# A change to a kernel

A Trainium2 kernel in raw Bass. Each change is traced through the code before it is run; then its result is given, and at the end why.

## The inputs

From the reference program:

~~~python
D_MODEL = 1024
BATCH = 1
SEQ = 512
DEPTH = 2
CHUNK = 64
N_META = 16
Q_BLOCK = 128
EPS = 1e-5
N_A_LAYERS = DEPTH // 2
N_B_LAYERS = DEPTH - N_A_LAYERS
DIFF_HEAD_DIM = 64
DIFF_HEADS = D_MODEL // (2 * DIFF_HEAD_DIM)
DIFF_V_DIM = 2 * DIFF_HEAD_DIM
ROPE_THETA = 500000.0
ROT_DIM = DIFF_HEAD_DIM // 4
MLA_HEADS = D_MODEL // 64
MLA_NOPE = 64
MLA_ROPE = 32
MLA_V = 64
Q_LORA = 3 * D_MODEL // 8
KV_LORA = D_MODEL // 4
MLA_ROPE_THETA = 10000.0
D_FF = 128 * ((8 * D_MODEL // 3 + 127) // 128)
CONV_W = 3
DEPTH_2 = 1
CONV_WIDTH = D_MODEL
CONV_K = 3
HEAD_DIM = 64
N_Q_HEADS = 8
N_KV_HEADS = 2
GQA_GROUP = N_Q_HEADS // N_KV_HEADS
WINDOW = 128
BLOCK = WINDOW
ROPE_THETA_2 = 10000.0
Q_WIDTH = N_Q_HEADS * HEAD_DIM
KV_WIDTH = N_KV_HEADS * HEAD_DIM
D_FF_2 = 2816
FFN_CONV_K = 3
IN_SIZES = (CONV_WIDTH, CONV_WIDTH, CONV_WIDTH, Q_WIDTH, KV_WIDTH, KV_WIDTH, D_MODEL, D_MODEL)
IN_WIDTH = sum(IN_SIZES)
IN_SPLITS = tuple(int(c) for c in np.cumsum(IN_SIZES)[:-1])
def setup_inputs(seed=0):
    out = dict(first_inputs(seed))
    for name, value in second_inputs(seed + 1).items():
        if name != "x":
            out[name + "_2"] = value
    return out
def setup_inputs(seed=0):
    import zlib
    import numpy as np
    out = dict(_drawn_inputs(seed))
    spreads = {}
    factors = {'kv_norm': 8.0,
     'kv_a_norm': 8.0,
     'b_attn_norm': 8.0,
     'b_q_a_norm': 8.0,
     'ffn_conv_b': 7.058,
     'norm_mix_w_2': 2.924,
     'b_attn_out_2': 44.136,
     'sinks_2': 43.346,
     'norm_ffn_w_2': 13.546,
     'ffn_conv_b_2': 18.775,
     'norm_final_w_2': 8.3,
     'b_in_2': 3.637}
    for name, (base, spread) in spreads.items():
        noise = np.random.default_rng([zlib.crc32(name.encode()), seed]).standard_normal(out[name].shape)
        drawn = base * np.exp(spread * noise) if base else spread * noise
        out[name] = __import__('jax').numpy.asarray(drawn.astype(out[name].dtype))
    for name, factor in factors.items():
        out[name] = (out[name] * factor).astype(out[name].dtype)
    return out
~~~

## The kernel

This version passes the check below. Parts that the changes do not touch are left out, as marked.

~~~python
from collections import namedtuple
from contextlib import ExitStack
import numpy as np
import concourse.bass as bass
from concourse import mybir
F32 = mybir.dt.float32
F32R = mybir.dt.float32r
I32 = mybir.dt.int32
ALU = mybir.AluOpType
ACT = mybir.ActivationFunctionType
AX = mybir.AxisListType
P = 128
D = 1024
KD = D // P
META = 16
SEQ = 512
T1 = META + SEQ
T2 = SEQ
T3 = SEQ + 4
CH = T1 // 2
# ... lines 21 to 98 left out
def ring(j):
    return (j + 2 * len([d for d in DOWNS.values() if d.j < j])) % 4
def chunk_slot(d, p, c):
    return (2 * ring(d.j) + 7 * p + c) % 8
def after_down(j):
    return j - KD in [d.j for d in DOWNS.values()]
# ... lines 105 to 141 left out
UNIT_COLS = (528, 400, 272, 144, 128)
HEAD_KEYS = 512 - UNIT_COLS[1]
# ... lines 144 to 162 left out
def wait(eng, semaphore, value):
    if not isinstance(value, int) or value > 0:
        eng.wait_ge(semaphore, value)
def program(nc, x_t, stream, params, positions, out):
    tabs_dram = nc.inline_tensor(rotary_tables(), "rotary_tables").ap()
    consts_dram = nc.inline_tensor(shape_constants(), "shape_constants").ap()
    with ExitStack() as ctx:
# ... lines 170 to 185 left out
        small = sb("small", [P, 128])
# ... lines 187 to 228 left out
        prob_b = [carve(n) for n in UNIT_COLS[:4]] + prob_b
# ... lines 230 to 248 left out
                                                    offset=form_at + n * 4 * 12 * (T1 // 2))
                            for n, part in enumerate(("hi", "lo"))]
        w_flat = w_raw[:, :, :].rearrange("p a n -> p (a n)")
        chunks_hi = w_hi[:, :, :].rearrange("p a (b n) -> p (a b) n", b=2)
        chunks_lo = w_lo[:, :, :].rearrange("p a (b n) -> p (a b) n", b=2)
        at[0] = 0
        y_val = carve(2 * T2).rearrange("p (a t) -> p a t", a=2)
        cc_val = carve(T2)
        cx_val = carve(T2)
        cb_val = carve(T2)
        mix_pad = carve(T2 + 2)
        mix_conv = carve(T2)
        mix_val = carve(T2)
        merged = (mix_val, mix_conv)
        o2 = carve(4 * T2).rearrange("p (g t) -> p g t", g=4)
        at_gates = at[0]
        k2 = carve(2 * T2).rearrange("p (g t) -> p g t", g=2)
        q2 = carve(4 * T2).rearrange("p (g t) -> p g t", g=4)
        vt2 = carve(T2)
        v2 = carve(T2).rearrange("p (b n) -> p b n", b=4)
        prob2 = carve(4 * 256).rearrange("p (i k) -> p i k", i=4)
        pt2 = carve(2 * 512).rearrange("p (b n) -> p b n", b=2)
        cos2 = carve(T2)
        sin2 = carve(T2)
        at_tables2 = at[0]
        swapped2 = carve(T2)
        at[0] = at_gates
        gates = carve(2 * KD * T2).rearrange("p (g t) -> p g t", g=2 * KD)
        at[0] = at_tables2
        ang, turns, red, pos_f = [carve(T2) for _ in range(4)]
        pos_i = turns.bitcast(I32)
# ... lines 280 to 286 stand in the diff
        lam_dot = small[:, 26:28]
        lam_exp = small[:, 28:30]
        sub_gain = small[:, 32:33]
        eps = small[:, 33:34]
        gain_c = small[:, 72:80]
        max2 = small[:, 40:44]
        neg2 = small[:, 44:48]
        sink_arg = small[:, 48:52]
        sink_exp = small[:, 52:56]
        sum2 = small[:, 56:60]
        den2 = small[:, 60:64]
        rec2 = small[:, 64:68]
        acc2 = o2[:, 0, :]
        sq2 = o2[:, 1:3, :]
        mean2 = sq[:, 0, 0:T2]
        r2 = sq[:, 1, 0:T2]
        r_c = acc[:, 0:T2]
        ps = ctx.enter_context(nc.psum_tensor("ps", [P, 8, 512], F32))
        flat = ps[:, :, :].rearrange("p b c -> p (b c)")
        x_loaded = [sem(f"x_loaded{i}") for i in range(4)]
        par_loaded = sem("par_loaded")
        cst_loaded = sem("cst_loaded")
        tab_loaded = sem("tab_loaded")
        tab2_loaded = sem("tab2_loaded")
        pos_loaded = sem("pos_loaded")
        raw_loaded = [sem(f"raw_loaded{i}") for i in range(4)]
        hi_ready = sem("hi_ready")
        lo_ready = sem("lo_ready")
        first_hi_done = sem("first_hi_done")
        first_lo_done = sem("first_lo_done")
        half_done = sem("half_done")
# ... lines 318 to 360 left out
        s_done = sem("s_done")
        corner_set = sem("corner_set")
        max_done = sem("max_done")
        exp_done = sem("exp_done")
# ... lines 365 to 417 left out
        form_hi_done = sem("form_hi_done")
        form_ready = sem("form_ready")
        u_copied = sem("u_copied")
        post_step = sem("post_step")
        WHOLE = KD // 2
        HALF = T2 // 2
        HALVES_OF_T = (slice(0, HALF), slice(HALF, T2))
        def last_root(n):
            return ps[:, 7 - 2 * n, 0:HALF]
        def token_half(n):
            return slice(META + n * HALF, META + (n + 1) * HALF)
        def part_result(m, n):
            if n:
                return ps[:, (2 * (m % 2), 2 * (m % 2), 1, 3)[m - WHOLE], (0, 0, HALF, HALF)[m - WHOLE]:][:, 0:HALF]
            return ps[:, (1, 3, 4, 5)[m - WHOLE], 0:HALF]
        def first_bank(hd, p):
            return p % 2 + (2 if isinstance(hd, int) and hd == 0 and p // 2 == 1 else 0)
        def chunks(T):
            return [(0, 0, T2)] if T == T2 else [(0, 0, T // 2), (1, T // 2, T // 2)]
        def result(j, T):
            b = 2 * (j % 2)
            return ps[:, b, 0:T2] if T == T2 else ps[:, b:b + 2, 0:T // 2]
        def cut(ap, T):
            return ap if T == T2 else ap.rearrange("p (c n) -> p c n", c=2)
        def tok(T):
            return slice(T1 - T, T1)
        def pcol(name, i=0):
            return par[:, PAR[name] + i:PAR[name] + i + 1]
        UNITS = 5
        def unit(idx):
            t = 4 - idx
# ... lines 449 to 455 stand in the diff
            return prob[:, slot // 2, slot % 2, :]
        def scores_b(idx):
            at_ = (3 * 512 - HEAD_KEYS, 2 * 512, 4 * 512, 4 * 512 + 272, 4 * 512 + 416)[idx]
            t, nq, _ = unit(idx)
            return flat[0:nq, at_:at_ + META + P * t]
        def transposed_b(idx):
            at_ = (5 * 512, 7 * 512, 5 * 512, 6 * 512, 5 * 512 + 384)[idx]
            return flat[:, at_:at_ + P * (5 - idx)]
        def output_b(h, idx):
            rows = slice(64 * (idx % 2), 64 * (idx % 2) + 64)
            nq = unit(idx)[1]
            bank = (3, 3, 2, 2, 2)[idx] if h + 1 < HEADS_B else (4, 4, 7, 7, 7)[idx]
            return ps[rows, bank, 0:P] if idx < 4 else ps[rows, bank, P:P + nq]
        def group_end(idx):
            return 2 if idx < 2 else 5
        def column_b(h, idx):
            return 5 * (h % 2) + idx
        def rows_b(h):
            return slice(64 * (h % 2), 64 * (h % 2) + 64)
        def rope_rows_b(h):
            return slice(0, ROPE) if h % 2 else slice(NOPE, QB)
        def piece_end(piece):
            if closes_half(piece):
                return half_done, J_P + half_of(piece) + 1
            n = PIECES.index(piece)
            return piece_done, len([p for p in PIECES[:n + 1] if not closes_half(p)])
        def pieces_until(kind, n):
            return PIECES.index((kind, n)) + 1
        def used_at(d, p, c):
            if c == C_A22:
# ... lines 486 to 551 left out
        def _(pool):
# ... lines 553 to 567 left out
            def lo_chunk(d, p, c):
# ... lines 569 to 571 left out
                src, slot = chunk_source(d, p, c), chunk_slot(d, p, c)
                for n in range(0, CHUNK, CHUNK // 2):
                    cols = slice(n, n + CHUNK // 2)
                    last = nc.gpsimd.tensor_tensor(chunks_lo[:, slot, cols], src[:, cols],
                                                   chunks_hi[:, slot, cols].bitcast(F32), ALU.subtract)
                last.then_inc(*((lo_ready, 2) if c == C_A22 else (chunk_lo, 1)))
            def first_lo_part():
                for n in range(LO_CUTS):
                    if n == 0:
                        pool.wait_ge(first_hi_done, 1)
                    elif n == LO_CUTS // 2:
# ... lines 583 to 593 left out
            for d in DOWNS.values():
# ... lines 595 to 612 left out
        def _(pe):
# ... lines 614 to 694 left out
            def product(d, p, c, q0=0, q1=4):
# ... lines 696 to 712 left out
                out_ap, slot = ps[:, bank, 0:d.T // 2], chunk_slot(d, p, c)
                for q in range(q0, q1):
# ... lines 715 to 720 left out
                    wh, wl = chunks_hi[:, slot, q * P:q * P + P], chunks_lo[:, slot, q * P:q * P + P]
# ... lines 722 to 734 left out
            def ffn(j, tl, x0, g0, T, norm, Tn=None, layer=0):
                Tn = Tn or T
                for n, g in enumerate(GROUPS):
# ... lines 738 to 742 left out
                    elif norm == N_F2 and n == len(GROUPS) - 1:
# ... lines 744 to 754 left out
            def last_tiles(j, tl, blocks):
                for n in range(2):
                    for m in range(WHOLE, KD):
                        if n == 0:
                            pe.wait_ge(lo_ready, j + m + 1)
                        elif m < WHOLE + 2:
# ... lines 761 to 809 left out
            def piece_a(hd, p, summed=None):
# ... lines 811 to 815 left out
                    pe.wait_ge(chunk_taken, 6 * hd + p - 1)
                if p == 0 and summed is not None:
                    pe.wait_ge(ln_done, N_SUB + summed + 1)
                for k in range(KD):
                    b = KD * m + k
                    if not c and (k == 0 or b % 6 == 0):
                        pe.wait_ge(lo_ready, J_A + 4 * hd + b // 6 + 1)
                    last = passes(ps[:, bank, 0:CH], J_A + b // 6, b % 6, x_hi, x_lo, k,
                                  slice(c * CH, c * CH + CH), k == 0, k == KD - 1)
                    if c and (b % 6 == 5):
                        last.then_inc(half_done, 1)
                if p < 5:
                    last.then_inc(chunk_done, 1)
            def raise_clock():
                for _ in range(15):
                    nc.tensor.matmul(ps[:, 5, 0:P], ones[:, :], ones[:, :], start=True, stop=True)
            def first_keys(k):
                if k < 6:
                    pe.wait_ge(*((first_lo_done, k // 2 + 1) if k < 2 * (LO_CUTS - 1) else (lo_ready, J_A + 1)))
                else:
                    pe.wait_ge(lo_ready, J_A + 2)
                pe.wait_ge(x_ready, X_A + k + 1)
                for c in range(2):
                    last = passes(ps[:, c, 0:CH], J_A + k // 6, k % 6, x_hi, x_lo, k,
                                  slice(c * CH, c * CH + CH), k == 0, k == KD - 1)
                    if k == KD - 1:
                        last.then_inc(chunk_done, 1)
                if k == 5:
                    pe.wait_ge(lo_ready, J_A + 1)
                    last.then_inc(half_done, 1)
            def scores(hd, turn, idx):
# ... lines 847 to 853 stand in the diff
                    q = q_buf[rows, turn % 2, q0:q0 + P]
                    nk = META + P * t
                    for k0, k1 in ((0, nk),) if idx else ((0, CH), (CH, nk)):
                        last = nc.tensor.matmul(flat[:, b + k0:b + k1], q, k_buf[rows, turn % 2, k0:k1],
                                                start=True, stop=True)
                last.then_inc(s_done, 1)
            def transposes(hd, turn, idx):
                t, nq, _ = unit(idx)
                u = 5 * hd + idx
                pb = prob_of(prob_slot(turn, idx))
                pe.wait_ge(a_ready, u + 1)
                wait(pe, pt_ready, u)
                if idx == 0:
                    pe.wait_ge(v_ready, hd + 1)
                    wait(pe, o_taken, u)
                for b in range(t):
                    last = nc.tensor.transpose(ps[:, 6, b * P:b * P + nq],
                                               pb[0:nq, META + b * P:META + b * P + P], ident[0:nq, 0:nq])
                bank, c = (6, t * P) if t < 4 else (7, 0)
                last = nc.tensor.transpose(ps[:, bank, c:c + P], pb[:, 0:P], ident)
                last.then_inc(t_done, 1)
            def values(hd, turn, idx):
                t, nq, _ = unit(idx)
                u = 5 * hd + idx
                up, par_ = (turn + idx) % 2, turn % 2
                pe.wait_ge(pt_ready, u + 1)
                wait(pe, o_taken, u)
                o = ps[:, 7, P:P + nq]
                for b in range(t):
                    nc.tensor.matmul(o, v_tok[:, par_, b * P:b * P + P], pt[:, up, b * P:b * P + nq],
                                     start=b == 0, stop=False)
                nc.tensor.matmul(o, v_meta[:, par_, 0:P], pt_meta[:, up, 0:nq],
                                 start=t == 0, stop=True).then_inc(pv_done, 1)
            def value_transposes(hd, par_):
# ... lines 888 to 890 left out
                for b in range(4):
                    nc.tensor.transpose(ps[:, 6, b * P:b * P + P], vt_buf[:, META + b * P:META + b * P + P], ident)
                nc.tensor.transpose(ps[:, 7, 0:P], vt_buf[:, 0:P], ident).then_inc(vt_done, 1)
            def value_group(n):
                b, c = divmod(n, 2)
                t0, nt = (META + P * b, P) if b < 4 else (0, META)
# ... lines 897 to 907 left out
            def piece_b(piece):
# ... lines 909 to 913 left out
                for c in range(2):
                    for k in range(n):
                        last = passes(ps[:, c, 0:CH], j, b0 + k, x_hi, x_lo, k0 + k, slice(c * CH, c * CH + CH),
                                      k == 0, k == n - 1)
                last.then_inc(piece_end(piece)[0], 1)
            def scores_of_b(h, idx):
# ... lines 920 to 930 left out
                for k0, k1 in ((HEAD_KEYS, META + P * t), (0, HEAD_KEYS)) if idx == 0 else ((0, META + P * t),):
# ... lines 932 to 936 left out
            def transposes_b(h, idx):
# ... lines 938 to 940 left out
                for b in range(t):
                    nc.tensor.transpose(dst[:, b * P:b * P + P], pb[:, META + b * P:META + b * P + P], ident)
# ... lines 943 to 958 left out
            def head_b(h):
# ... lines 960 to 964 left out
                    fills = [lambda: output_blocks(0, 0, 0, 5)]
                elif h == HEADS_B - 2:
                    fills = [lambda: output_blocks(0, 1, 0, 6)]
                elif not more:
                    fills = [lambda: (output_blocks(0, 0, 5), output_blocks(0, 1, 6)), lambda: output_blocks(1, 0, 0, 6)]
                fills += [None] * (2 - len(fills))
                transposes_b(h, 0), transposes_b(h, 1)
                if more:
                    scores_of_b(h + 1, 0), scores_of_b(h + 1, 1)
                else:
                    pe.wait_ge(o_taken_b, 5 * h)
                if fills[0]:
                    fills[0]()
                if more:
                    for idx in range(2, 5):
                        scores_of_b(h + 1, idx)
                for idx in range(2, 5):
                    transposes_b(h, idx)
                values_of_b(h, 0, 1).then_inc(pv_done_b, 2)
                if fills[1]:
                    fills[1]()
                values_of_b(h, 2, 3)
                values_of_b(h, 4).then_inc(pv_done_b, 3)
                if not more:
                    output_blocks(1, 1, 0, 6)
            def sub_sum(n, par_, bank0=0, pieces=0):
                pe.wait_ge(r_ready, N_SUB + n)
                norm_sum(SQ[N_SUB] + n + 1, T1, sq[:, par_, :], sq_ready, bank0, pieces)
            def wo_blocks(m, n, b0, b1):
                pair_blocks(J_WO, TL_WO, m, n, KD, g_hi, g_lo, T1, (g_ready, G_WO), b0, b1)
# ... lines 995 to 1004 stand in the diff
                    step(values, idx)
                    if idx == 3:
                        piece_a(hd + 1, 4)
                if sums:
                    sub_sum(hd - 1, 1 - par_, 0, 6 * hd + 11)
# ... lines 1010 to 1025 stand in the diff
                transposes(hd, par_, 4)
                wo_blocks(0, 0, 6, 7), wo_blocks(0, 1, 6, 7)
                values(hd, par_, 4)
                pe.wait_ge(exp_done, 5 * HEADS_A)
                pe.wait_ge(r_ready, N_SUB + HEADS_A - 1)
                wo_blocks(1, 0, 0, 3)
                sub_sum(HEADS_A - 1, 1, 4)
                wo_blocks(1, 0, 3, 6), wo_blocks(1, 1, 0, 6)
            pe.wait_ge(consts_set, 1)
            raise_clock()
            first_sum(0), first_sum(1)
            first_keys(0), first_keys(1)
            for k in range(2, 6):
                first_sum(k)
            first_keys(2), first_keys(3)
            first_sum(6), first_sum(7)
            for k in range(4, KD):
                first_keys(k)
            for p in range(2, 5):
                piece_a(0, p)
            scores(0, 0, 0)
            piece_a(0, 5)
            pe.wait_ge(blocks_clear, 1)
            pe.wait_ge(cst_loaded, 16)
            value_transposes(0, 0)
            head_a(0, 0, sums=False, before=False)
            head_a(1, 1, before=False)
            with pe.Fori(0, (HEADS_A - 4) // 2) as i:
                for n in range(2):
                    head_a(2 * i + 2 + n, n)
            head_a(HEADS_A - 2, 0)
# ... lines 1057 to 1149 left out
        def _(dve):
# ... lines 1151 to 1195 left out
            def last_residual2(j):
# ... lines 1197 to 1211 left out
                for m in range(WHOLE):
                    dve.wait_ge(half_done, j + m + 1)
                    V.tensor_tensor(h[:, m, META:T1], result(j + m, T2), h[:, m, META:T1], ALU.add).then_inc(tile_taken, 1)
# ... lines 1215 to 1230 left out
            def weight_sum(d, p, c):
# ... lines 1232 to 1240 left out
                elif c == C_S2:
                    dve.wait_ge(sum_step, steps + 1)
                    V.tensor_tensor(s2, a11, s1, ALU.subtract).then_inc(sum_step, 1)
                elif c == C_S4:
# ... lines 1245 to 1252 left out
            def sum_low(d, p, c):
                slot = chunk_slot(d, p, c)
                dve.wait_ge(*hi_at(d, p, c))
                V.tensor_tensor(chunks_lo[:, slot, :], chunk_source(d, p, c), chunks_hi[:, slot, :].bitcast(F32),
# ... lines 1257 to 1358 left out
            def last_residual1(j, tl, T):
# ... lines 1360 to 1367 left out
                for m in range(KD):
# ... lines 1369 to 1374 left out
                    V.scalar_tensor_tensor(x_lo[:, m, 0:T2], h[:, m, META:T1], gain_c[:, m:m + 1],
# ... lines 1376 to 1395 left out
            def ffn(j, tl, layer, g0, T, norm, norm_next, gain=None, x0=0, Tn=None):
# ... lines 1397 to 1399 left out
                for n, g in enumerate(GROUPS):
# ... lines 1401 to 1415 left out
                    elif layer == 1:
# ... lines 1417 to 1428 left out
                    elif n < len(GROUPS) - 1:
                        residual(j, tl, Tn)
                    elif layer == 1:
                        dve.wait_ge(tab2_made, 2)
                        V.tensor_scalar(sin2, sin2, cst[:, 3 * P + 1:3 * P + 2], None, ALU.mult).then_inc(ang_step, 1)
                        last_residual1(j, tl, Tn)
                    else:
                        residual(j, tl, T, norm_next, gain, x0)
                    j, tl = j + KD, tl + KD
            def rotate(rows, cols, dst, steps):
                V.tensor_tensor(swapped[rows, cols], swapped[rows, cols], sin_r[rows, cols], ALU.mult).then_inc(rot_step, 1)
                dve.wait_ge(rot_step, steps + 1)
                V.tensor_tensor(dst, dst, swapped[rows, cols], ALU.add).then_inc(qk_ready, 1)
            def piece_a(hd, par_, p):
                m, c = divmod(p, 2)
                cols = slice(c * CH, c * CH + CH)
                if p < 5:
                    dve.wait_ge(chunk_done, 5 * hd + p + 1)
                else:
                    dve.wait_ge(half_done, J_A + 4 * hd + 4)
                src = ps[:, first_bank(hd, p), 0:CH]
                if m == 2:
                    V.tensor_tensor(vt_buf[:, cols], src, r[:, cols], ALU.mult).then_inc(chunk_taken, 1)
                    return
                dst = (k_buf, q_buf)[m]
                if not c:
                    wait(dve, qk_ready, 2 * hd + m)
                V.tensor_tensor(dst[:, par_, cols], src, cos_r[:, cols], ALU.mult).then_inc(rot_step, 1)
                V.stream_shuffle(swapped[:, cols], src, SWAP8).then_inc(chunk_taken, 1)
                if c:
                    dve.wait_ge(chunk_taken, 6 * hd + p + 1)
                    dve.wait_ge(rot_step, 6 * hd + 3 * m + 2)
# ... lines 1461 to 1474 stand in the diff
                u, slot, nk = 5 * hd + idx, prob_slot(turn, idx), META + P * t
                dve.wait_ge(exp_done, u + 1)
                rec = recips[0:nq, slot:slot + 2]
                V.reciprocal(rec, sums[0:nq, slot:slot + 2]).then_inc(comb_step, 1)
                dve.wait_ge(comb_step, 3 * u + 1)
                p0, p1 = prob_of(slot)[0:nq, 0:nk], prob_of(slot + 1)[0:nq, 0:nk]
                V.tensor_scalar(rec[:, 1:2], rec[:, 1:2], neg_lam[0:nq, :], None, ALU.mult).then_inc(comb_step, 1)
                dve.wait_ge(comb_step, 3 * u + 2)
                V.tensor_scalar(p1, p1, rec[:, 1:2], None, ALU.mult).then_inc(comb_step, 1)
                dve.wait_ge(comb_step, 3 * u + 3)
                V.scalar_tensor_tensor(p0, p0, rec[:, 0:1], p1, ALU.mult, ALU.add).then_inc(a_ready, 1)
            def take_output(hd, turn, idx):
                t, nq, q0 = unit(idx)
                dve.wait_ge(pv_done, 5 * hd + idx + 1)
                V.tensor_copy(o_buf[:, hd, q0:q0 + nq], ps[:, 7, P:P + nq]).then_inc(o_taken, 1)
            def maximum_b(h, idx):
                t, nq, _ = unit(idx)
                s, c = scores_b(idx), column_b(h, idx)
                dve.wait_ge(s_done_b, 5 * h + group_end(idx))
                if t:
                    V.memset(s[0:64, META + P * t - 64:], NEG).then_inc(corner_set_b, 1)
                    dve.wait_ge(corner_set_b, 4 * h + idx + 1)
                V.tensor_reduce(neg_max_b[0:nq, c:c + 1], s, AX.X, ALU.max, negate=True).then_inc(max_done_b, 1)
            def scale_b(h, units):
                c = column_b(h, units[0])
                dve.wait_ge(exp_done_b, 5 * h + units[-1] + 1)
                V.reciprocal(recips_b[:, c:c + len(units)], sums_b[:, c:c + len(units)]).then_inc(rec_done_b, 1)
                dve.wait_ge(rec_done_b, 2 * h + (2 if units[0] else 1))
                for idx in units:
                    t, nq, _ = unit(idx)
                    p, c = prob_b[idx][0:nq, 0:META + P * t], column_b(h, idx)
# ... lines 1506 to 1513 left out
            def rotate_begin(g):
                src = ps[:, 0:2, 0:CH]
# ... lines 1516 to 1524 left out
                V.tensor_tensor(rot_b, rot_b, swapped[:, :], ALU.add).then_inc(rope_summed, 1)
            def head_b(h):
                more = h + 1 < HEADS_B
                if h:
                    for idx in range(2, 5):
                        take_output_b(h - 1, idx)
                scale_b(h, (2, 3, 4))
                if more:
                    maximum_b(h + 1, 0), maximum_b(h + 1, 1)
                if h % 4 == 2 and h + 2 < HEADS_B:
                    rotate_end((h + 2) // 4)
                if h % 2 and 2 < h < HEADS_B - 1:
                    output_parts((h - 3) // 2)
                if h == HEADS_B - 2:
                    output_parts(PAIRS - 2)
                if more:
                    scale_b(h + 1, (0, 1))
                    for idx in range(2, 5):
                        maximum_b(h + 1, idx)
                take_output_b(h, 0), take_output_b(h, 1)
                if h % 4 == 1 and h + 3 < HEADS_B:
                    rotate_begin((h + 3) // 4)
            def sub_scale(n):
                dve.wait_ge(r_ready, N_SUB + n + 1)
                V.scalar_tensor_tensor(o_buf[:, n, :], o_buf[:, n, :], sub_gain, acc[:, :],
                                       ALU.mult, ALU.mult).then_inc(sub_step, 1)
            def sub_hi(n):
                dve.wait_ge(sub_step, n + 1)
                V.tensor_copy(g_hi[:, n, :], o_buf[:, n, :]).then_inc(gh_done, 1)
            def sub_lo(n):
                dve.wait_ge(gh_done, G_WO + n + 1)
# ... lines 1556 to 1563 stand in the diff
                    piece_a(hd + 1, 1 - par_, idx)
                    take_output(hd, par_, idx)
                piece_a(hd + 1, 1 - par_, 4)
                maximum(hd + 1, 1 - par_, 0)
                piece_a(hd + 1, 1 - par_, 5)
                take_output(hd, par_, 4)
# ... lines 1570 to 1587 stand in the diff
                sub_lo(hd - 1)
                take_output(hd, par_, 3), take_output(hd, par_, 4)
                dve.wait_ge(o_taken, 5 * HEADS_A)
                sub_scale(hd), sub_hi(hd), sub_lo(hd)
            V.memset(ones[:, :], 1.0)
            V.memset(eps, EPS).then_inc(consts_set, 1)
            V.memset(acc[:, :], 0.0).then_inc(acc_step, 1)
            dve.wait_ge(par_loaded, 16)
            V.tensor_tensor(gain_c, par[:, PAR["final_norm"]:PAR["final_norm"] + KD],
                            par[:, PAR["norm_mix"]:PAR["norm_mix"] + KD], ALU.mult).then_inc(gain_c_made, 1)
            dve.wait_ge(gain_c_made, 1)
            for m in range(4):
                dve.wait_ge(x_loaded[m // 2], 16)
                scaled_operand(m, "a_attn_norm", X_A, T1)
            for m in range(4, KD):
                dve.wait_ge(xh_done, X_A + m + 1)
                V.scalar_tensor_tensor(x_lo[:, m, :], h[:, m, :], pcol("a_attn_norm", m), x_hi[:, m, :].bitcast(F32),
                                       ALU.mult, ALU.subtract).then_inc(x_ready, 1)
            lam = par[:, PAR["lam"]:PAR["lam"] + 256].rearrange("p (a b d) -> p a b d", a=2, b=2)
            prod = swapped[:, 0:128].rearrange("p (a d) -> p a d", a=2)
            V.tensor_tensor(prod, lam[:, :, 0, :], lam[:, :, 1, :], ALU.mult).then_inc(lam_step, 1)
            dve.wait_ge(lam_step, 1)
            V.tensor_reduce(lam_dot, prod, AX.X, ALU.add).then_inc(lam_step, 1)
            V.tensor_scalar(sub_gain, pcol("a_sub"), 1.0 - LAM_INIT, None, ALU.mult).then_inc(lam_step, 1)
            dve.wait_ge(tab_loaded, 32)
            dve.wait_ge(r_ready, N_A + 1)
            V.tensor_tensor(cos_r, cos_t, r[:, :], ALU.mult).then_inc(tabs_made, 1)
            V.tensor_tensor(sin_r, sin_t, r[:, :], ALU.mult).then_inc(tabs_made, 1)
            dve.wait_ge(tabs_made, 2)
            dve.wait_ge(lam_step, 3)
            for p in range(5):
# ... lines 1619 to 1622 left out
            maximum(0, 0, 0)
# ... lines 1624 to 1689 left out
            for buf in (k_b, q_b):
                for slot in (1, 3):
                    V.memset(buf[ROPE:NOPE, slot, :], 0.0)
# ... lines 1693 to 1761 left out
            def window_scores(u):
# ... lines 1763 to 1766 left out
                s = flat[:, 2048:3072].rearrange("p (i k) -> p i k", i=4)[:, :, k0:]
# ... lines 1768 to 1770 left out
                V.tensor_reduce(max2, prob2[:, :, k0:], AX.X, ALU.max).then_inc(max2_step, 1)
# ... lines 1772 to 1794 left out
            for m in range(TILES_C + 1):
# ... lines 1796 to 1807 left out
                if 2 <= m < 2 + KD:
                    hm = h[:, m - 2, META:T1]
# ... lines 1810 to 1848 left out
        def _(act):
# ... lines 1850 to 1906 left out
            def inverse_rms(norm, features, T, dst, bank0=6, mean=None):
# ... lines 1908 to 1913 left out
                A.activation(cut(dst[:, 0:T], T), src, ACT.Ln, bias=eps, scale=1.0 / features).then_inc(ln_done, 1)
                act.wait_ge(ln_done, norm + 1)
                A.activation(dst[:, 0:T], dst[:, 0:T], ACT.Exp, scale=-0.5).then_inc(r_ready, 1)
            def residual(j, tl, T, norm=None):
# ... lines 1918 to 1924 left out
                else:
                    for m in range(WHOLE):
                        hi_part(j + m + 3)
                        square(h[:, m, tok(T)], m, SQ[norm], (tile_taken, tl + m + 1), (acc_step, ACC[norm] + m), T)
                        if m < 2:
                            A.activation(h[:, m, META:T1], h[:, m, META:T1], ACT.Copy,
# ... lines 1931 to 1943 left out
            def last_rms(n):
                cols = HALVES_OF_T[n]
                act.wait_ge(ss_ready, N_FIN2 + 1 + n)
                A.activation(r[:, cols], ps[:, 6, cols], ACT.Ln, bias=eps, scale=1.0 / D).then_inc(ln_done, 1)
# ... lines 1948 to 1950 left out
            def last_residual1(j, tl):
                for m in range(KD):
                    hi_part(j + m + 3)
                    act.wait_ge(tile_taken, tl + m + 1)
                    A.activation(x_hi[:, m, 0:T2], h[:, m, META:T1], ACT.Copy, scale=gain_c[:, m:m + 1]
                                 ).then_inc(xh_done, 1)
                    act.wait_ge(acc_step, ACC[N_FIN1] + max(2 * m, 2))
                    hm = h[:, m, META:T1]
                    A.activation(sq[:, m % 2, 0:T2], hm, ACT.Square).then_inc(sq_ready, 1)
                    A.activation(sq2[:, m % 2, :], hm, ACT.Square, scale=pcol("final_norm", m)).then_inc(sq_ready, 1)
            def ffn(j, tl, layer, T, norm, norm_next, Tn=None):
                f, pair0, Tn = 0, FF * layer, Tn or T
                for n, g in enumerate(GROUPS):
# ... lines 1964 to 1967 left out
                    def convolved(q, i=0, between=None):
# ... lines 1969 to 1971 left out
                        A.activation(conv[:, 0:Tn], a_pad[:, T - Tn:T], ACT.Identity,
                                     bias=par[:, bass.ds(b + 2 * i, 1)],
# ... lines 1974 to 1979 left out
                    with act.Fori(0, g // 2 - (1 if d else 0)) as i:
                        for q in range(2):
                            hi_part(j + 2 * q + 3, i)
                            convolved(q, i)
                            hi_part(j + 2 * q + 4, i)
                    if d:
                        hi_part(d.j - 1)
                        convolved(g - 2)
                        hi_chunk(d, 0, C_A11), hi_chunk(d, 0, C_S1)
                        hi_chunk(d, 0, C_S2), hi_chunk(d, 0, C_A12)
                        convolved(g - 1, 0, lambda: (hi_chunk(d, 0, C_S3), hi_chunk(d, 0, C_S4)))
                    j, tl, f = j + 2 * g, tl + 2 * g, f + g
                    if layer == 0 and n == len(GROUPS) - 1:
                        act.wait_ge(half_done, DOWNS[0, 1].j + KD)
                        act.dma_start(cos_t, tabs_dram[2]).then_inc(tab2_loaded, 16)
                        act.dma_start(sin_t, tabs_dram[3]).then_inc(tab2_loaded, 16)
                    if layer == 1 and n == len(GROUPS) - 1:
                        act.wait_ge(half_done, DOWNS[1, 1].j + KD)
                        act.wait_ge(ang_step, 18)
                        A.activation(sin2, red, ACT.Sin).then_inc(tab2_made, 1)
                        A.activation(cos2, pos_f, ACT.Sin).then_inc(tab2_made, 1)
                    if n == len(GROUPS) - 1:
                        log_exp_tables()
                    if d:
                        down(d, pair0 + f + layer + 1)
                    elif layer == 1 and n == len(GROUPS) - 1:
                        last_residual1(j, tl)
                    else:
                        residual(j, tl, Tn, norm_next if n == len(GROUPS) - 1 else None)
                    j, tl = j + KD, tl + KD
# ... lines 2010 to 2021 stand in the diff
                u, up = 5 * hd + idx, (turn + idx) % 2
                act.wait_ge(t_done, u + 1)
                wait(act, pv_done, u - 1)
                if t:
                    A.activation(pt[:, up, 0:t * P], ps[:, 6, 0:t * P], ACT.Copy)
                bank, c = (6, t * P) if t < 4 else (7, 0)
                A.activation(pt_meta[0:META, up, 0:nq], ps[0:META, bank, c:c + nq], ACT.Copy).then_inc(pt_ready, 1)
            def take_values(hd, par_):
                act.wait_ge(vt_done, hd + 1)
                A.activation(v_tok[:, par_, :], ps[:, 6, :], ACT.Copy)
                A.activation(v_meta[0:META, par_, :], ps[0:META, 7, 0:P], ACT.Copy).then_inc(v_ready, 1)
            def sub_square(n, par_):
                square(o_buf[:, n, :], par_, 0, (o_taken, 5 * n + 5), (ss_ready, N_SUB + n - 1), T1)
            def sub_rms(n, bank0=0):
                wait(act, sub_step, n)
                inverse_rms(N_SUB + n, P, T1, acc, bank0)
            def head_a(hd, par_, j, i=0):
                sums = not isinstance(hd, int) or hd
                for idx in range(5):
                    if idx == 4:
                        take_transposed(hd, par_, idx)
                        exps(hd + 1, 1 - par_, 0)
                    else:
                        exps(hd, par_, idx + 1)
                        take_transposed(hd, par_, idx)
                    if sums and idx == 0:
                        sub_square(hd - 1, 1 - par_)
                    if idx != 1:
                        hi_part(j + 3 + (0, None, 1, 2, 3)[idx], i, 8)
                take_values(hd + 1, 1 - par_)
                if isinstance(hd, int) and hd == HEADS_A - 2:
                    sub_square(hd, par_)
                if sums:
# ... lines 2055 to 2064 left out
            def take_group(n):
                b, c = divmod(n, 2)
                nt = P if b < 4 else META
# ... lines 2068 to 2072 left out
            def take_piece(piece):
# ... lines 2074 to 2077 left out
                for h in (2 * p, 2 * p + 1):
                    last = A.activation(cut(buf[rows_b(h), h % 4, :], T1), ps[rows_b(h), 0:2, 0:CH], ACT.Copy,
# ... lines 2080 to 2086 left out
            def exps_b(h, idx):
# ... lines 2088 to 2091 left out
                A.activation(prob_b[idx][0:nq, 0:s.shape[1]], s, ACT.Exp, bias=neg_max_b[0:nq, c:c + 1],
                             accum_out=sums_b[0:nq, c:c + 1]).then_inc(exp_done_b, 1)
# ... lines 2094 to 2102 left out
            def head_b(h):
# ... lines 2104 to 2124 left out
                elif h < 4:
                    hi_part(J_P + 2 + h)
                elif h % 2 == 0 and h < 14:
# ... lines 2128 to 2218 left out
            for m in range(TILES_C):
# ... lines 2220 to 2223 left out
                for u in range(8):
# ... lines 2225 to 2229 left out
                    if m == unit2_at(u) + 1:
                        k0 = 0 if u % 4 else P
                        act.wait_ge(max2_step, 4 * u + 4)
                        for i in range(4):
                            last = A.activation(prob2[:, i, k0:], prob2[:, i, k0:], ACT.Exp, bias=neg2[:, i:i + 1],
                                                accum_out=sum2[:, i:i + 1])
# ... lines 2236 to 2249 left out
                elif m == 1:
                    dst = vt2
                elif m < 6:
                    dst = q2[:, m - 2, :]
                elif jj < KD:
# ... lines 2255 to 2261 left out
                A.activation(dst, y_val[:, m % 2, :], func, bias=pcol("b_in", m)).then_inc(y_ready, 1)
# ... lines 2263 to 2309 left out
    for hd in range(HEADS_A):
# ... lines 2311 to 2338 left out
def parameters(i):
# ... lines 2340 to 2345 left out
    values = {
# ... lines 2347 to 2357 left out
    return np.concatenate([values[name] for name, _ in PAR_SIZES], axis=1)
# ... lines 2359 to 2378 left out
~~~

## The check

Each version is built for the chip and then run in the instruction-level simulator with its race detector on. The run must end, and the outputs must be finite and agree with the reference within bounds. A version can fail by a data race, a semaphore race, a deadlock, NaN or inf, wrong values, a read of memory that it has not written, or a refusal by the build. The simulator fills memory that was never written with NaN and refuses most reads of bytes that still belong to an earlier tile.

## Change 1, to the kernel above

~~~diff
--- before.py
+++ after.py
@@ -280,7 +280,7 @@
         neg_max_b = small[:, 80:90]
         sums_b = small[:, 90:100]
         recips_b = small[:, 100:110]
-        neg_max = small[:, 0:8]
+        neg_max = small[:, 110:120]
         sums = small[:, 8:16]
         recips = small[:, 16:24]
         neg_lam = small[:, 24:25]
@@ -449,7 +449,13 @@
             nq = P if t else META
             return t, nq, (META + P * (t - 1) if t else 0)
         def s_base(idx, m):
-            return (2 + 2 * m) * 512 + 512 - (0 if idx else CH)
+            if idx < 2:
+                return (2 + 3 * m) * 512 if idx else (2 + 2 * m) * 512 + 512 - CH
+            return (3 + m) * 512 + (0, UNIT_COLS[2], UNIT_COLS[2] + UNIT_COLS[3])[idx - 2]
+        def both_maps(idx, nk):
+            b, apart = s_base(idx, 0), s_base(idx, 1) - s_base(idx, 0)
+            start = b // 512 * 512
+            return flat[:, start:start + 2 * apart].rearrange("p (m c) -> p m c", m=2)[:, :, b - start:b - start + nk]
         def prob_slot(turn, idx):
             return 2 * ((turn + idx) % 2)
         def prob_of(slot):
@@ -847,7 +853,9 @@
                 t, nq, q0 = unit(idx)
                 if idx == 0:
                     pe.wait_ge(qk_ready, 2 * hd + 2)
-                wait(pe, exp_done, 5 * hd + idx)
+                    wait(pe, exp_done, 5 * hd)
+                elif idx == 1:
+                    pe.wait_ge(exp_done, 5 * hd + 1)
                 for m in range(2):
                     rows = slice(64 * m, 64 * m + 64)
                     b = s_base(idx, m)
@@ -995,10 +1003,10 @@
             def head_a(hd, par_, sums=True, before=True):
                 def step(f, idx):
                     f(hd, par_, idx)
+                for idx in range(1, 5):
+                    step(scores, idx)
                 for idx in range(5):
-                    if idx < 4:
-                        step(scores, idx + 1)
-                    else:
+                    if idx == 4:
                         scores(hd + 1, 1 - par_, 0)
                     step(transposes, idx)
                     piece_a(hd + 1, (0, 1, 2, 3, 5)[idx], hd - 2 if before else None)
@@ -1010,16 +1018,18 @@
                 value_transposes(hd + 1, 1 - par_)
             def last_head_a():
                 hd, par_ = HEADS_A - 1, 1
-                scores(hd, par_, 1), transposes(hd, par_, 0)
+                for idx in range(1, 5):
+                    scores(hd, par_, idx)
+                transposes(hd, par_, 0)
                 sub_sum(HEADS_A - 2, 0)
-                scores(hd, par_, 2), values(hd, par_, 0)
+                values(hd, par_, 0)
                 transposes(hd, par_, 1)
                 pe.wait_ge(ln_done, N_SUB + HEADS_A - 1)
                 wo_blocks(0, 0, 0, 5)
-                scores(hd, par_, 3), values(hd, par_, 1)
+                values(hd, par_, 1)
                 transposes(hd, par_, 2)
                 wo_blocks(0, 1, 0, 5)
-                scores(hd, par_, 4), values(hd, par_, 2)
+                values(hd, par_, 2)
                 transposes(hd, par_, 3)
                 wo_blocks(0, 0, 5, 6), wo_blocks(0, 1, 5, 6)
                 values(hd, par_, 3)
@@ -1461,14 +1471,13 @@
                     rotate(slice(0, P), slice(0, T1), dst[:, par_, :], 6 * hd + 3 * m + 2)
             def maximum(hd, turn, idx):
                 t, nq, _ = unit(idx)
-                slot, nk = prob_slot(turn, idx), META + P * t
-                b = s_base(idx, 0)
-                dve.wait_ge(s_done, 5 * hd + idx + 1)
-                both = flat[:, 1024:3072].rearrange("p (m c) -> p m c", m=2)[:, :, b % 1024:]
+                nk = META + P * t
+                dve.wait_ge(s_done, 5 * hd + (5 if idx else 1))
+                both = both_maps(idx, nk)
                 if t:
                     V.memset(both[0:64, :, nk - 64:nk], NEG).then_inc(corner_set, 1)
                     dve.wait_ge(corner_set, 4 * hd + idx + 1)
-                V.tensor_reduce(neg_max[0:nq, slot:slot + 2], both[0:nq, :, 0:nk], AX.X, ALU.max,
+                V.tensor_reduce(neg_max[0:nq, 2 * idx:2 * idx + 2], both[0:nq, :, 0:nk], AX.X, ALU.max,
                                 negate=True).then_inc(max_done, 1)
             def combine(hd, turn, idx):
                 t, nq, _ = unit(idx)
@@ -1556,8 +1565,9 @@
                 V.tensor_tensor(g_lo[:, n, :], o_buf[:, n, :], g_hi[:, n, :].bitcast(F32),
                                 ALU.subtract).then_inc(g_ready, 1)
             def head_a(hd, par_, norms=True):
+                for idx in range(1, 5):
+                    maximum(hd, par_, idx)
                 for idx in range(4):
-                    maximum(hd, par_, idx + 1)
                     if norms and idx < 3:
                         (sub_scale, sub_hi, sub_lo)[idx](hd - 2)
                     combine(hd, par_, idx + 1)
@@ -1570,18 +1580,16 @@
                 combine(hd + 1, 1 - par_, 0)
             def last_head_a():
                 hd, par_ = HEADS_A - 1, 1
-                maximum(hd, par_, 1)
+                for idx in range(1, 5):
+                    maximum(hd, par_, idx)
                 sub_scale(hd - 2)
                 combine(hd, par_, 1)
-                maximum(hd, par_, 2)
                 take_output(hd, par_, 0)
                 sub_hi(hd - 2), sub_lo(hd - 2)
                 combine(hd, par_, 2)
-                maximum(hd, par_, 3)
                 take_output(hd, par_, 1)
                 sub_scale(hd - 1)
                 combine(hd, par_, 3)
-                maximum(hd, par_, 4)
                 take_output(hd, par_, 2)
                 sub_hi(hd - 1)
                 combine(hd, par_, 4)
@@ -2010,12 +2018,12 @@
             def exps(hd, turn, idx):
                 t, nq, _ = unit(idx)
                 u, slot, nk = 5 * hd + idx, prob_slot(turn, idx), META + P * t
-                act.wait_ge(max_done, u + 1)
+                act.wait_ge(max_done, 5 * hd + (5 if idx > 1 else idx + 1))
                 wait(act, t_done, u - 1)
                 for m in range(2):
                     b, c = s_base(idx, m), slot + m
                     last = A.activation(prob_of(c)[0:nq, 0:nk], flat[0:nq, b:b + nk], ACT.Exp,
-                                        bias=neg_max[0:nq, c:c + 1], accum_out=sums[0:nq, c:c + 1])
+                                        bias=neg_max[0:nq, 2 * idx + m:2 * idx + m + 1], accum_out=sums[0:nq, c:c + 1])
                 last.then_inc(exp_done, 1)
             def take_transposed(hd, turn, idx):
                 t, nq, _ = unit(idx)
~~~

### Trace

1. The diff, hunk by hunk.
   - `neg_max` moves from `small[:, 0:8]` to `small[:, 110:120]`.
   - `s_base` gives new PSUM places for units 1 to 4, and `both_maps` is new.
   - PE `scores`: the wait on `exp_done` stays for idx 0, becomes `5 * hd + 1` for idx 1, and goes for idx 2 to 4.
   - PE `head_a` and `last_head_a`: scores 1 to 4 are issued at the head's start.
   - DVE `maximum`: waits `s_done` for all five units when idx > 0, reads through `both_maps`, writes `neg_max` columns `2 * idx`.
   - DVE `head_a` and `last_head_a`: maxima 1 to 4 come first.
   - ACT `exps`: waits `max_done` 5hd+5 when idx > 1; bias from column `2 * idx + m`.

2. PSUM places, with CH = 264 and nk = 528, 400, 272, 144, 16.
   - idx 0: 1272..1800 and 2296..2824, so banks 2 and 3, and banks 4 and 5, as before.
   - idx 1: 1024..1424 (bank 2) and 2560..2960 (bank 5).
   - idx 2: 1536..1808 and 2048..2320. idx 3: 1808..1952 and 2320..2464. idx 4: 1952..1968 and 2464..2480. These share banks 3 and 4.
   Units 1 to 4 are disjoint. Each matmul stays in one bank; idx 0 splits at 1272 + 264 = 1536, the bank edge.

3. `both_maps`. idx 0: start 1024, apart 1024, columns 248..776 of 1024. idx 1: start 1024, apart 1536, end 4096, which equals the size of `flat`; columns 0..400. idx 2 to 4: start 1536, apart 512, columns 0..272, 272..416, 416..432. Each m step lands on `s_base(idx, 1)`. The memset writes 4-byte F32 on partitions 0..63, and the reduce has one PSUM input, so both are legal.

4. Do the `start=True` matmuls of idx 3 and 4 spoil idx 2 in the same bank? The Trainium skill's PSUM page says a first matmul clears has-written bits over the bank but not data. Each score is one matmul with `start=True, stop=True`, so no later accumulation needs those bits. The scores stay.

5. May PE overwrite too early? Head 0: `scores(0,0,0)` skips its wait (5·0). `scores(0,0,1)` waits `exp_done` 1, raised after both maps of unit 0 were read by ACT. Units 2 to 4 overwrite banks 3 and 4, and follow that wait on the PE queue. Middle trip, hd = 3: idx 1 waits 16, meaning units through (3,0). `scores(4, .., 0)` overwrites every place of head 3 and waits `exp_done` 20, all five units. With units 1 to 4 in disjoint places, that and the wait of idx 1 make the waits removed for idx 2 to 4 unneeded. The DVE's reads come earlier through `max_done` into `exps`.

6. Bank conflicts between DVE, ACT and PE. Maxima 1 to 4 wait `s_done` 5hd+5, so PE has finished all scores of the head; one increment on the last matmul suffices, since the skill's TensorE page has matmuls complete in program order. `exps(hd, 1)` starts at `max_done` 5hd+2 and reads banks 2 and 5, while DVE may be in maxima 2 to 4 on banks 3 and 4: different banks. `exps` 2 to 4 read banks 3 and 4 and wait 5hd+5, when no maximum of the head remains. `maximum(hd+1, 0)` needs `scores(hd+1, 0)`, which waited for all exps. No pair meets.

7. Other users of banks 2 to 5 during the loop. `piece_a` takes banks 0 and 1, except `hd == 0` with p 2 and 3, which precede `scores(0,0,0)` and its wait on `qk_ready` 2. Transposes use 6 and 7, values 7, `sub_sum` starts at bank 0. In the last head, `wo_blocks(1, ...)` and `sub_sum(HEADS_A - 1, 1, 4)` follow `pe.wait_ge(exp_done, 5 * HEADS_A)`. The bank inside `pair_blocks` is left out. `wo_blocks(0, ..)` formerly ran while bank 3 and 5 scores were live; whether it touches bank 2 or 4 is not printed, but `result(j, T)` gives banks 0..1 or 2..3 per j parity, and the delay of `wo_blocks(1, ..)` past the exps fits m = 0 in banks 0 and 1.

8. `neg_max` bytes. The printed names in `small` end at `recips_b` 100:110, and the tile has 128 columns; 110:120 holds 2·4+2 = 10. No printed name takes them; any use in left-out lines is unknown. Does `maximum(hd+1, idx)` overwrite a bias still being read? Its `s_done` wait follows PE's `exp_done` wait of 5hd+5, so every exp of head hd has finished.

9. `sums` and `prob` still use two alternating slots. `exps` of unit u waits `t_done` u-1, so unit u-2 is transposed; that transposition waited `a_ready` u-1, hence `combine` of u-2 has finished with `sums` and `prob`. This wait is unchanged.

10. `corner_set`: the DVE order stays 0, 1, 2, 3 per head, and the waits 4hd+idx+1 count 4 memsets per head (idx 4 has t = 0). Head 1, idx 1: wait 6, after 4 + 2 memsets. `max_done` rises in order 0 to 4, so its thresholds are unambiguous.

11. Can the new order deadlock? PE at head hd needs `exp_done` 5hd+1. That exp is issued in ACT's previous head after `take_transposed(hd-1, 4)`, whose transposes PE has already issued. It needs `maximum(hd, 0)`, issued by DVE after piece 4 of head hd, which PE has already computed. Head 0 has its `maximum(0, 0, 0)` in the start-up; ACT's start-up is left out.
    Then DVE: `combine(hd, 0)` precedes maxima 1 to 4, so `transposes(hd, 0)` is served. The maxima need only scores 1 to 4, which need nothing beyond `exp_done` 5hd+1. `exps(hd, 2)` needs max 5 and `t_done` 5hd+1; PE's transposes 0 needs only `a_ready` and `pt_ready` of earlier units. `sub_scale` now follows four maxima instead of one, but none of these needs it. No cycle appears.

12. Last head: PE issues four scores, then transposes 0, `sub_sum(HEADS_A - 2, 0)`. DVE runs four maxima, then `sub_scale(hd - 2)`, `combine` 1 and so on; the remaining order is the old one minus maxima. `s_done` reaches 5·HEADS_A from scores that wait only for unit 0's exp. ACT's last head is left out, and the `max_done` waits of its `exps` are met by these maxima.

13. `k_buf`/`q_buf`: DVE writes the other parity's buffers in `piece_a(hd+1, ...)`, last read by head hd-1's scores. DVE has passed `s_done` for all of hd-1, so that write is ordered.

14. Weighing: no printed line gives a fault. The riskiest new access is ACT reading banks 2 and 5 while DVE still works the later maxima; the new `s_base` puts those in banks 3 and 4, and `5 if idx > 1` closes the rest. What remains open is a left-out use of `small` columns 110:120 or of bank 2 or 4. The forecast is a pass.

Verdict before the run: it passes the check (chance of passing: 88 in 100).

### Result

The version passed the check. It also gave the right result on a Trainium2 chip.

## Why change 1 passed

A near version failed with a data race:

~~~text
PsumBankConflict: PSUM bank conflict (core 0): DVE WRITE(ps) and the earlier PE WRITE(ps) both use PSUM bank 2, partitions 0-31, and nothing orders them: the earlier instruction is PE instruction #1540 and engine DVE is only synchronized with PE instructions through #1537.
Prior Instruction I-2538 :  PE Matmult out=[dt.float32@ps_set+1440:[[4096, 128], [1, 16]]] in=[dt.float32@scratch_set+528:[[15680, 64], [1, 16]], dt.float32@scratch_set+1584:[[15680, 64], [1, 128]]] start_tensor_calc=True stop_tensor_calc=True tile_size=(64, 128) tile_position=(0, 0) 
[cut]
~~~

From that version to this one (the hunks that bear on the fault; 3 others are left out):

~~~diff
--- before.py
+++ after.py
@@ -450,5 +450,11 @@
             return t, nq, (META + P * (t - 1) if t else 0)
         def s_base(idx, m):
-            return (2 + 2 * m) * 512 + (512 - CH, 512, 0, UNIT_COLS[2], UNIT_COLS[2] + UNIT_COLS[3])[idx]
+            if idx < 2:
+                return (2 + 3 * m) * 512 if idx else (2 + 2 * m) * 512 + 512 - CH
+            return (3 + m) * 512 + (0, UNIT_COLS[2], UNIT_COLS[2] + UNIT_COLS[3])[idx - 2]
+        def both_maps(idx, nk):
+            b, apart = s_base(idx, 0), s_base(idx, 1) - s_base(idx, 0)
+            start = b // 512 * 512
+            return flat[:, start:start + 2 * apart].rearrange("p (m c) -> p m c", m=2)[:, :, b - start:b - start + nk]
         def prob_slot(turn, idx):
             return 2 * ((turn + idx) % 2)
@@ -1466,12 +1472,11 @@
             def maximum(hd, turn, idx):
                 t, nq, _ = unit(idx)
-                slot, nk = prob_slot(turn, idx), META + P * t
-                b = s_base(idx, 0)
-                dve.wait_ge(s_done, 5 * hd + idx + 1)
-                both = flat[:, 1024:3072].rearrange("p (m c) -> p m c", m=2)[:, :, b % 1024:]
+                nk = META + P * t
+                dve.wait_ge(s_done, 5 * hd + (5 if idx else 1))
+                both = both_maps(idx, nk)
                 if t:
                     V.memset(both[0:64, :, nk - 64:nk], NEG).then_inc(corner_set, 1)
                     dve.wait_ge(corner_set, 4 * hd + idx + 1)
-                V.tensor_reduce(neg_max[0:nq, slot:slot + 2], both[0:nq, :, 0:nk], AX.X, ALU.max,
+                V.tensor_reduce(neg_max[0:nq, 2 * idx:2 * idx + 2], both[0:nq, :, 0:nk], AX.X, ALU.max,
                                 negate=True).then_inc(max_done, 1)
             def combine(hd, turn, idx):
@@ -2015,10 +2019,10 @@
                 t, nq, _ = unit(idx)
                 u, slot, nk = 5 * hd + idx, prob_slot(turn, idx), META + P * t
-                act.wait_ge(max_done, u + 1)
+                act.wait_ge(max_done, 5 * hd + (5 if idx > 1 else idx + 1))
                 wait(act, t_done, u - 1)
                 for m in range(2):
                     b, c = s_base(idx, m), slot + m
                     last = A.activation(prob_of(c)[0:nq, 0:nk], flat[0:nq, b:b + nk], ACT.Exp,
-                                        bias=neg_max[0:nq, c:c + 1], accum_out=sums[0:nq, c:c + 1])
+                                        bias=neg_max[0:nq, 2 * idx + m:2 * idx + m + 1], accum_out=sums[0:nq, c:c + 1])
                 last.then_inc(exp_done, 1)
             def take_transposed(hd, turn, idx):
~~~

The place most likely to break is the DVE corner memset while PE is still writing later score units into the same PSUM bank. PE now issues scores 1 to 4 in a row. In the near version PE already did so, but `maximum` waited only `5 * hd + idx + 1`.

There the old `s_base` put units 2, 3 and 4, map 0, in bank 2 at 1024, 1296 and 1440. The message's matmul writes `ps_set+1440` with 16 columns, which is unit 4, map 0. It does not name the DVE write's unit. Likely it is the unit 2 memset, since DVE was synchronized only through #1537, three before #1540, and units 3 and 4 issue two matmuls each. The columns are disjoint; the bank and partitions 0-31 suffice, as the message says. The Trainium skill's PSUM page gives the same rule: bank × quadrant, not address.

Here `dve.wait_ge(s_done, 5 * hd + (5 if idx else 1))` holds every maximum of units 1 to 4 until the last score matmul. The new `s_base` puts unit 1 in banks 2 and 5 and units 2 to 4 in banks 3 and 4. So `exps` of unit 1 can run beside later maxima, while `5 if idx > 1` holds the other exps. The near version's chip result is not run.

The trace in hindsight. The forecast was right. Step 6 decided it, closing the PE–DVE pair by the `s_done` wait and the ACT–DVE pair by banks.

Step 5 is false in "overwrites every place of head 3": unit 0 writes 1272..1800 and 2296..2824, so it misses, for example, unit 4's 1952..1968; its wait of 20 still covers all reads.

Step 11 is false in "needs only `a_ready` and `pt_ready` of earlier units": transposes 0 waits for `a_ready` u+1, its own unit, and also `v_ready` hd+1 and `o_taken` u.

Steps 7, 8, 11 and 12 lean in part on left-out lines: the bank in `pair_blocks`, columns 110:120 of `small`, ACT's start-up and its last head. The pass shows no fault from these in the simulator; the chip run gave right results.

To carry over. When score matmuls are issued in a batch and several units share a PSUM bank, check that each other engine's access to that bank waits for the last matmul writing it, even at disjoint columns, and that units read while others are still being worked lie in other banks.
